# DSA attention: the last query tile's near mask is folded into its bias by GpSimd instead of being added in PSUM by TensorE

A Trainium2 kernel in raw Bass, reviewed for correctness before it was run.

## The reference

~~~python
import math
import jax
import jax.numpy as jnp
from jax import lax
import numpy as np
D_MODEL = 1024
BATCH = 1
SEQ = 512
DEPTH = 4
N_MIXERS = 3
N_HEADS = 16
HEAD_DIM = 64
Q_DIM = N_HEADS * HEAD_DIM
N_KV_HEADS = 4
GQA_GROUP = N_HEADS // N_KV_HEADS
WINDOW = 128
BLOCK = 128
GMLP_WIDTH = D_MODEL
GMLP_CHUNK = 128
GMLP_GROUPS = 8
GMLP_GROUP_DIM = GMLP_WIDTH // GMLP_GROUPS
KV_RANK = 128
IDX_HEADS = 8
IDX_DIM = 64
TOPK_MAX = 256
REL_BUCKETS = 32
REL_MAX_DIST = 128
D_FF = 2816
CONV_WIDTH = 3
EPS = 1e-6
SWA_IN = (N_HEADS + 2 * N_KV_HEADS) * HEAD_DIM
DSA_SPLITS = (Q_DIM, Q_DIM + KV_RANK, Q_DIM + KV_RANK + IDX_HEADS * IDX_DIM, Q_DIM + KV_RANK + IDX_HEADS * IDX_DIM + IDX_DIM)
DSA_IN = DSA_SPLITS[3] + IDX_HEADS
kernel_name = 'hybrid_swa_gmlp_dsa_convffn'
def rms_norm(x, g):
    xf = x.astype(jnp.float32)
    y = xf * lax.rsqrt(jnp.mean(xf * xf, axis=-1, keepdims=True) + EPS)
    return (y * g.astype(jnp.float32)).astype(x.dtype)
def layer_norm(x, g, b):
    xf = x.astype(jnp.float32)
    mu = jnp.mean(xf, axis=-1, keepdims=True)
    var = jnp.mean(jnp.square(xf - mu), axis=-1, keepdims=True)
    y = (xf - mu) * lax.rsqrt(var + EPS) * g.astype(jnp.float32) + b.astype(jnp.float32)
    return y.astype(x.dtype)
def rel_bucket(dist):
    max_exact = REL_BUCKETS // 2
    d = jnp.maximum(dist, 0)
    df = jnp.maximum(d, 1).astype(jnp.float32)
    large = max_exact + (jnp.log(df / max_exact) / math.log(REL_MAX_DIST / max_exact) * (REL_BUCKETS - max_exact)).astype(jnp.int32)
    large = jnp.minimum(large, REL_BUCKETS - 1)
    return jnp.where(d < max_exact, d, large)
def to_blocks(t):
    b, s = t.shape[:2]
    return jnp.moveaxis(t.reshape((b, s // BLOCK, BLOCK) + t.shape[2:]), 1, 0)
def from_blocks(t):
    nb, b = t.shape[:2]
    return jnp.moveaxis(t, 0, 1).reshape((b, nb * BLOCK) + t.shape[3:])
def swa_sink_attention(x, w_in, sinks, w_out, rel_bias):
    b, s, _ = x.shape
    nb = s // BLOCK
    q, k, v = jnp.split(x @ w_in, [Q_DIM, Q_DIM + N_KV_HEADS * HEAD_DIM], axis=-1)
    q = q.reshape(b, s, N_KV_HEADS, GQA_GROUP, HEAD_DIM)
    def with_prev(t):
        t = t.reshape(b, nb, BLOCK, N_KV_HEADS, HEAD_DIM)
        prev = jnp.pad(t, ((0, 0), (1, 0), (0, 0), (0, 0), (0, 0)))[:, :-1]
        return jnp.moveaxis(jnp.concatenate([prev, t], axis=2), 1, 0)
    kw, vw = with_prev(k), with_prev(v)
    q_pos = jnp.arange(BLOCK)[:, None] + BLOCK
    k_pos = jnp.arange(2 * BLOCK)[None, :]
    dist = q_pos - k_pos
    band = (dist >= 0) & (dist < WINDOW)
    first = (jnp.arange(nb) == 0)[:, None, None]
    mask = band[None] & ~(first & (k_pos < BLOCK)[None])
    bias = rel_bias[rel_bucket(dist)].astype(jnp.float32)
    bias = bias.reshape(BLOCK, 2 * BLOCK, N_KV_HEADS, GQA_GROUP).transpose(2, 3, 0, 1)
    sink = sinks.astype(jnp.float32).reshape(N_KV_HEADS, GQA_GROUP)[..., None, None]
    scale = HEAD_DIM ** -0.5
    def block_attn(args):
        qb, kb, vb, mb = args
        sc = jnp.einsum('bqkgd,bskd->bkgqs', qb, kb).astype(jnp.float32) * scale + bias
        sc = jnp.where(mb, sc, -jnp.inf)
        m = jnp.maximum(jnp.max(sc, axis=-1, keepdims=True), sink)
        p = jnp.exp(sc - m)
        p = p / (jnp.sum(p, axis=-1, keepdims=True) + jnp.exp(sink - m))
        return jnp.einsum('bkgqs,bskd->bqkgd', p.astype(vb.dtype), vb)
    o = lax.map(block_attn, (to_blocks(q), kw, vw, mask))
    return from_blocks(o).reshape(b, s, Q_DIM) @ w_out
def chunked_gmlp(x, w_in, ln_g, ln_b, w_s, b_s, w_out):
    b, s, _ = x.shape
    nc = s // GMLP_CHUNK
    u, v = jnp.split(jax.nn.gelu(x @ w_in), 2, axis=-1)
    v = layer_norm(v, ln_g, ln_b).reshape(b, nc, GMLP_CHUNK, GMLP_GROUPS, GMLP_GROUP_DIM)
    causal = jnp.tril(jnp.ones((GMLP_CHUNK, GMLP_CHUNK), dtype=bool))
    ws = jnp.where(causal, w_s, jnp.zeros_like(w_s))
    mixed = jnp.einsum('gts,bnsgc->bntgc', ws, v) + b_s.T[:, :, None]
    return (u * mixed.reshape(b, s, GMLP_WIDTH)) @ w_out
def dsa_attention(x, w_in, kv_norm_g, kidx_norm_g, w_uk, w_uv, w_out, rel_bias):
    b, s, _ = x.shape
    top_k = min(TOPK_MAX, s // 4)
    q, c_kv, q_idx, k_idx, w_idx = jnp.split(x @ w_in, list(DSA_SPLITS), axis=-1)
    q = q.reshape(b, s, N_HEADS, HEAD_DIM)
    c_kv = rms_norm(c_kv, kv_norm_g)
    q_abs = jnp.einsum('bshd,rhd->bshr', q, w_uk)
    q_idx = q_idx.reshape(b, s, IDX_HEADS, IDX_DIM)
    k_idx = rms_norm(k_idx, kidx_norm_g)
    w_idx = w_idx * (IDX_HEADS ** -0.5 * IDX_DIM ** -0.5)
    key_pos = jnp.arange(s)
    scale = HEAD_DIM ** -0.5
    def block(args):
        n, qa, qi, wi = args
        q_pos = n * BLOCK + jnp.arange(BLOCK)
        sc = jax.nn.relu(jnp.einsum('bqhd,bsd->bqhs', qi, k_idx))
        sc = jnp.einsum('bqh,bqhs->bqs', wi, sc).astype(jnp.float32)
        sc = jnp.where(key_pos[None, :] <= q_pos[:, None], sc, -jnp.inf)
        _, idx = lax.top_k(sc, top_k)
        c_sel = jax.vmap(lambda c, i: c[i])(c_kv, idx)
        dist = q_pos[None, :, None] - idx
        bias = jnp.moveaxis(rel_bias[rel_bucket(dist)], -1, 1).astype(jnp.float32)
        logits = jnp.einsum('bqhr,bqkr->bhqk', qa, c_sel).astype(jnp.float32) * scale + bias
        logits = jnp.where((dist >= 0)[:, None], logits, -jnp.inf)
        p = jax.nn.softmax(logits, axis=-1).astype(c_sel.dtype)
        return jnp.einsum('bhqk,bqkr->bqhr', p, c_sel)
    nb = s // BLOCK
    o_lat = from_blocks(lax.map(block, (jnp.arange(nb), to_blocks(q_abs), to_blocks(q_idx), to_blocks(w_idx))))
    o = jnp.einsum('bshr,rhd->bshd', o_lat, w_uv).reshape(b, s, Q_DIM)
    return o @ w_out
def conv_ffn(x, w_up, conv_w, conv_b, w_down):
    h = x @ w_up
    ch = h.shape[-1]
    h = lax.conv_general_dilated(h, conv_w[:, None, :], window_strides=(1,), padding=((CONV_WIDTH - 1, 0),), dimension_numbers=('NWC', 'WIO', 'NWC'), feature_group_count=ch) + conv_b
    gate, val = jnp.split(h, 2, axis=-1)
    return (jax.nn.silu(gate) * val) @ w_down
def setup_inputs(seed: int = 0) -> dict:
    key = jax.random.key(seed)
    ks = list(jax.random.split(key, 128))
    def nrm(shape, scale):
        return jax.random.normal(ks.pop(), shape, jnp.float32) * scale
    def gain(n):
        return 1.0 + nrm((n,), 0.02)
    inp = {}
    inp['x'] = nrm((BATCH, SEQ, D_MODEL), 1.0)
    inp['rel_bias'] = nrm((REL_BUCKETS, N_HEADS), 0.5)
    for i in range(DEPTH):
        p = 'l%d_' % i
        inp[p + 'norm_pre_mix'] = gain(D_MODEL)
        inp[p + 'norm_post_mix'] = gain(D_MODEL)
        kind = i % N_MIXERS
        if kind == 0:
            inp[p + 'attn_w_in'] = nrm((D_MODEL, SWA_IN), D_MODEL ** -0.5)
            inp[p + 'attn_sinks'] = nrm((N_HEADS,), 0.5)
            inp[p + 'attn_w_out'] = nrm((Q_DIM, D_MODEL), Q_DIM ** -0.5)
        elif kind == 1:
            inp[p + 'gmlp_w_in'] = nrm((D_MODEL, 2 * GMLP_WIDTH), D_MODEL ** -0.5)
            inp[p + 'gmlp_ln_g'] = gain(GMLP_WIDTH)
            inp[p + 'gmlp_ln_b'] = nrm((GMLP_WIDTH,), 0.02)
            inp[p + 'gmlp_w_s'] = nrm((GMLP_GROUPS, GMLP_CHUNK, GMLP_CHUNK), GMLP_CHUNK ** -0.5)
            inp[p + 'gmlp_b_s'] = 1.0 + nrm((GMLP_GROUPS, GMLP_CHUNK), 0.02)
            inp[p + 'gmlp_w_out'] = nrm((GMLP_WIDTH, D_MODEL), GMLP_WIDTH ** -0.5)
        else:
            inp[p + 'dsa_w_in'] = nrm((D_MODEL, DSA_IN), D_MODEL ** -0.5)
            inp[p + 'dsa_kv_norm'] = gain(KV_RANK)
            inp[p + 'dsa_kidx_norm'] = gain(IDX_DIM)
            inp[p + 'dsa_w_uk'] = nrm((KV_RANK, N_HEADS, HEAD_DIM), KV_RANK ** -0.5)
            inp[p + 'dsa_w_uv'] = nrm((KV_RANK, N_HEADS, HEAD_DIM), KV_RANK ** -0.5)
            inp[p + 'dsa_w_out'] = nrm((Q_DIM, D_MODEL), Q_DIM ** -0.5)
        inp[p + 'norm_pre_ffn'] = gain(D_MODEL)
        inp[p + 'norm_post_ffn'] = gain(D_MODEL)
        inp[p + 'ffn_w_up'] = nrm((D_MODEL, 2 * D_FF), D_MODEL ** -0.5)
        inp[p + 'ffn_conv_w'] = nrm((CONV_WIDTH, 2 * D_FF), CONV_WIDTH ** -0.5)
        inp[p + 'ffn_conv_b'] = nrm((2 * D_FF,), 0.02)
        inp[p + 'ffn_w_down'] = nrm((D_FF, D_MODEL), D_FF ** -0.5)
    return inp
def reference(x, rel_bias,
              l0_norm_pre_mix, l0_norm_post_mix, l0_attn_w_in, l0_attn_sinks, l0_attn_w_out,
              l0_norm_pre_ffn, l0_norm_post_ffn, l0_ffn_w_up, l0_ffn_conv_w, l0_ffn_conv_b, l0_ffn_w_down,
              l1_norm_pre_mix, l1_norm_post_mix, l1_gmlp_w_in, l1_gmlp_ln_g, l1_gmlp_ln_b, l1_gmlp_w_s, l1_gmlp_b_s, l1_gmlp_w_out,
              l1_norm_pre_ffn, l1_norm_post_ffn, l1_ffn_w_up, l1_ffn_conv_w, l1_ffn_conv_b, l1_ffn_w_down,
              l2_norm_pre_mix, l2_norm_post_mix, l2_dsa_w_in, l2_dsa_kv_norm, l2_dsa_kidx_norm, l2_dsa_w_uk, l2_dsa_w_uv, l2_dsa_w_out,
              l2_norm_pre_ffn, l2_norm_post_ffn, l2_ffn_w_up, l2_ffn_conv_w, l2_ffn_conv_b, l2_ffn_w_down,
              l3_norm_pre_mix, l3_norm_post_mix, l3_attn_w_in, l3_attn_sinks, l3_attn_w_out,
              l3_norm_pre_ffn, l3_norm_post_ffn, l3_ffn_w_up, l3_ffn_conv_w, l3_ffn_conv_b, l3_ffn_w_down):
    mixers = [
        (l0_attn_w_in, l0_attn_sinks, l0_attn_w_out),
        (l1_gmlp_w_in, l1_gmlp_ln_g, l1_gmlp_ln_b, l1_gmlp_w_s, l1_gmlp_b_s, l1_gmlp_w_out),
        (l2_dsa_w_in, l2_dsa_kv_norm, l2_dsa_kidx_norm, l2_dsa_w_uk, l2_dsa_w_uv, l2_dsa_w_out),
        (l3_attn_w_in, l3_attn_sinks, l3_attn_w_out),
    ]
    norms = [
        (l0_norm_pre_mix, l0_norm_post_mix, l0_norm_pre_ffn, l0_norm_post_ffn),
        (l1_norm_pre_mix, l1_norm_post_mix, l1_norm_pre_ffn, l1_norm_post_ffn),
        (l2_norm_pre_mix, l2_norm_post_mix, l2_norm_pre_ffn, l2_norm_post_ffn),
        (l3_norm_pre_mix, l3_norm_post_mix, l3_norm_pre_ffn, l3_norm_post_ffn),
    ]
    ffns = [
        (l0_ffn_w_up, l0_ffn_conv_w, l0_ffn_conv_b, l0_ffn_w_down),
        (l1_ffn_w_up, l1_ffn_conv_w, l1_ffn_conv_b, l1_ffn_w_down),
        (l2_ffn_w_up, l2_ffn_conv_w, l2_ffn_conv_b, l2_ffn_w_down),
        (l3_ffn_w_up, l3_ffn_conv_w, l3_ffn_conv_b, l3_ffn_w_down),
    ]
    for i in range(DEPTH):
        pre_mix, post_mix, pre_ffn, post_ffn = norms[i]
        h = rms_norm(x, pre_mix)
        kind = i % N_MIXERS
        if kind == 0:
            m = swa_sink_attention(h, *mixers[i], rel_bias)
        elif kind == 1:
            m = chunked_gmlp(h, *mixers[i])
        else:
            m = dsa_attention(h, *mixers[i], rel_bias)
        x = x + rms_norm(m, post_mix)
        x = x + rms_norm(conv_ffn(rms_norm(x, pre_ffn), *ffns[i]), post_ffn)
    return x
_drawn_inputs = setup_inputs
def setup_inputs(seed=0):
    import zlib
    import numpy as np
    out = dict(_drawn_inputs(seed))
    spreads = {}
    factors = {'l0_attn_sinks': 2.736,
     'l1_gmlp_ln_g': 3.302,
     'l1_gmlp_ln_b': 3.334,
     'l1_gmlp_b_s': 2.727,
     'l1_norm_post_ffn': 2.734,
     'l2_norm_post_mix': 5.353,
     'l2_dsa_kv_norm': 5.234,
     'l2_norm_pre_ffn': 5.07,
     'l2_norm_post_ffn': 7.042,
     'l2_ffn_conv_b': 4.846,
     'l3_norm_pre_mix': 6.759,
     'l3_norm_post_mix': 31.069,
     'l3_attn_sinks': 50.724,
     'l3_norm_pre_ffn': 22.154,
     'l3_norm_post_ffn': 42.908,
     'l3_ffn_conv_b': 21.685}
    for name, (base, spread) in spreads.items():
        noise = np.random.default_rng([zlib.crc32(name.encode()), seed]).standard_normal(out[name].shape)
        drawn = base * np.exp(spread * noise) if base else spread * noise
        out[name] = jnp.asarray(drawn.astype(out[name].dtype))
    for name, factor in factors.items():
        out[name] = (out[name] * factor).astype(out[name].dtype)
    return out
~~~

## The kernel before

This version passed the check below.

Parts that the change does not touch are left out, as marked.

~~~python
import math
from contextlib import ExitStack
import numpy as np
import concourse.bass as bass
from concourse import mybir
P = 128
D = 1024
SEQ = 512
DEPTH = 4
KT = D // P
TT = SEQ // P
HEADS = 16
HD = 64
KV_HEADS = 4
PAIRS = HEADS // 2
FF = 2816
FFT = FF // P
GROUPS = 8
IDX_HEADS = 8
IDX_IN = P + HD + IDX_HEADS
TOPK = 128
BUCKETS = 32
MAX_DIST = 128
EPS = 1e-6
RING = 4
RAW = 4
AHEAD = RING
KINDS = [i % 3 for i in range(DEPTH)]
IN_SLABS = {0: 12, 1: 16, 2: 16}
OUT_SLABS = D // P
UP_SLABS = 2 * FFT
LAYER_SLABS = [IN_SLABS[k] + OUT_SLABS + UP_SLABS + FFT for k in KINDS]
BASE = [sum(LAYER_SLABS[:i]) for i in range(DEPTH)]
SLABS = sum(LAYER_SLABS)
UNITS = PAIRS * TT
DOUBLES = UNITS // 2
ATT = {0: 0, 2: 1, 3: 2}
MASKED = -1.0e30
FUTURE = -1.0e38
TAKEN = -3.0e38
REV = 384
# ... lines 42 to 55 left out
def build(nc, slabs, x_in, gains, conv, sinks, rel_bias, onehot, wsT, ln_g, ln_b, b_s, kv_g, kidx_g, out):
    f32, f32r, bf16 = mybir.dt.float32, mybir.dt.float32r, mybir.dt.bfloat16
    ALU = mybir.AluOpType
    ACT = mybir.ActivationFunctionType
    AX = mybir.AxisListType
    bias_dram = [nc.dram_tensor(f"bias_dram{t}", [P, HEADS, 2 * P], f32, kind="Internal").ap() for t in range(2)]
    bias_rows = nc.dram_tensor("bias_rows", [HEADS, 2 * REV], f32, kind="Internal").ap()
    with ExitStack() as ctx:
        def sb(name, shape, dt=f32):
            return ctx.enter_context(nc.sbuf_tensor(name, shape, dt))
        def sem(name):
            return ctx.enter_context(nc.semaphore(name))
# ... lines 68 to 105 left out
        ps = ctx.enter_context(nc.psum_tensor("ps", [P, 8, SEQ], f32))
# ... lines 107 to 126 left out
        m_done = sem("m_done")
        squared = sem("squared")
        post_rt = sem("post_rt")
        post_r = sem("post_r")
        post_y = sem("post_y")
        x_new = sem("x_new")
        tail_ms = sem("tail_ms")
        tail_z = sem("tail_z")
        pre_rt = sem("pre_rt")
        pre_r = sem("pre_r")
        xn_made = sem("xn_made")
        xn_T = sem("xn_T")
        h_hi_made = sem("h_hi_made")
        h_made = sem("h_made")
        tap2 = sem("tap2")
        tap1 = sem("tap1")
        tap0 = sem("tap0")
        silu_done = sem("silu_done")
        gated = sem("gated")
        a_hi_made = sem("a_hi_made")
        a_made = sem("a_made")
        kv_ready = sem("kv_ready")
        q_ev = sem("q_ev")
        at_scores = sem("at_scores")
        at_tail = sem("at_tail")
        at_added = sem("at_added")
        at_exp = sem("at_exp")
        at_recip = sem("at_recip")
        at_norm = sem("at_norm")
        at_pT = sem("at_pT")
        at_pT_ev = [sem(f"at_pT_ev{i}") for i in range(2)]
        at_values = sem("at_values")
        at_o_ev = sem("at_o_ev")
        sw_scores = sem("sw_scores")
        sw_added = sem("sw_added")
        sw_sink = sem("sw_sink")
        sw_exp = sem("sw_exp")
        sw_recip = sem("sw_recip")
        sw_norm = sem("sw_norm")
        sw_pT = sem("sw_pT")
        sw_pT_ev = sem("sw_pT_ev")
        sw_merged = sem("sw_merged")
        sw_parted = sem("sw_parted")
        sw_values = sem("sw_values")
        sw_last_ev = sem("sw_last_ev")
        sw_o_ev = sem("sw_o_ev")
        v_ev = sem("v_ev")
        bn1 = sem("bn1")
        bn2 = sem("bn2")
        bn_ms = sem("bn_ms")
        bn_rt = sem("bn_rt")
        bn_r = sem("bn_r")
        ln1 = sem("ln1")
        ln2 = sem("ln2")
        ln_done = sem("ln_done")
# ... lines 182 to 206 left out
        K_AT, Q_AT, QI_AT, SC_AT, KI_AT = 8, 16, 0, 4, 7
        WS = act[:, 8:10, :].rearrange("p a (g t) -> p (a g) t", t=P)
        LNG = act[:, 10:12, :]
        LNB = act[:, 12:14, :]
        BS = act[:, 14:16, :].rearrange("p a (g t) -> p (a g) t", t=P)
        U_AT = 16
        EXTRA = 3
        AFTER_POOL = {}
# ... lines 215 to 217 left out
        EARLY = 4
        SQUARES = TT + 2 * TT * (2 * DEPTH - 1) + TT - 1
        EARLY_TILES = {}
# ... lines 221 to 225 left out
        flat_act_r = act_r.rearrange("p a b -> p (a b)")
        early_raw = bias.rearrange("p h s -> p (h s)").rearrange("p (j d) -> p j d", j=EARLY)
        def passed(c):
            return sum(n <= c for n in EARLY_TILES)
# ... lines 230 to 233 left out
        def early_made(c):
            n = max(b for b in EARLY_TILES if b <= c)
            return EARLY * (passed(n) - 1) + c - n + 1
        def weight_pair(part, n):
            if early(n):
                b = max(b for b in EARLY_TILES if b <= n)
                start = SEQ * EARLY_TILES[b][(n - b) // 2] + 2 * D * part
                return flat_act_r[:, start:start + 2 * D].rearrange("p (s d) -> p s d", s=2)
            return (w_hi, w_lo)[part][:, n % RING:n % RING + 2, :]
        def weight(part, c):
            if early(c):
                n = max(b for b in EARLY_TILES if b <= c)
                return weight_pair(part, c - (c - n) % 2)[:, (c - n) % 2, :]
            return (w_hi, w_lo)[part][:, c % RING, :]
        def input_places(c, tiles):
            if c >= tiles - 4:
                return h_hi[:, c - tiles + 4, :], h_lo[:, c - tiles + 4, :]
            return a_hi[:, c % 2, :], a_lo[:, c % 2, :]
        def two(ap):
            return ap.rearrange("p (a b) -> p a b", a=2)
        def toks(t):
            return slice(t * P, (t + 1) * P)
        flat_work = work.rearrange("p a b -> p (a b)")
        AT_OUT = 6
        AT_LAG, AT_VALUES_LAG = 3, 4
        AT_SET = 10 * P
        flat_act = act.rearrange("p a b -> p (a b)")
        AT_A_HI = {2 * c + 6: c for c in range(OUT_SLABS)}
        AT_A_LO = {2 * c + 7: c for c in range(OUT_SLABS)}
        AT_FILL = {DOUBLES: (0, (0, 1)), DOUBLES + 1: (0, (2, 3)), DOUBLES + 2: (1, (0, 1)), DOUBLES + 3: (1, (2, 3))}
        AT_LAST_QUERY = {0: range(0, 3), 1: range(3, 6), 2: range(6, KT)}
        def at_tiles(d):
            return ((3, 0), (2, 1))[d % 2]
        def at_places(flat, start, d, i):
            first, second = ((t + 1) * P for t in at_tiles(d))
            start, w = (start, first) if i == 0 else (start + 2 * first, second)
            return flat[:, start:start + 2 * w].rearrange("p (e c) -> p e c", e=2)
        def at_scored(d, i):
            return at_places(flat_act, AT_SET * (d % 3), d, i)
        def at_probs_T(d, i):
            return at_places(flat_work, AT_SET * (d % 3), d, i)
        IDX_STEPS = (TT - 1) * IDX_HEADS // 2
        CHOOSING = slice(P, SEQ)
        IDX_FILL = {1: ((4, 2, 6),), 3: ((4, 6, 8), (5, 0, 2)), 5: ((5, 2, 4),), 8: ((5, 4, 8),)}
        mask = g_pre[:, 0:(TT - 1) * SEQ // 2].bitcast(bf16).rearrange("p (t c) -> p t c", c=SEQ)
        def idx_step(i):
            return i // (TT - 1), i % (TT - 1) + 1
        SW_Q, SW_OUT, SW_OUT_LAST, SW_PT = 4, 6, 5, 7
        SW_SPLIT = PAIRS - 2
        keep_cur = same_tile[:, :].bitcast(mybir.dt.int32)
        def window(b):
            return [t for t in (b - 1, b) if t >= 0]
        def tiles_of(d):
            return 2 * (d % 2), 2 * (d % 2) + 1
        def width(b):
            return len(window(b)) * P
        def sw_pair(d):
            start = 4 * (P + 1) * (d % 4)
            return flat_work[:, start:start + 4 * (P + 1)].rearrange("p (b e c) -> p b e c", b=2, e=2)
        def sw_scored(d, i):
            return sw_pair(d)[:, i, :, :]
        def sw_own(d):
            start = 16 * (P + 1) + SEQ * (d % 3)
            return flat_work[:, start:start + SEQ].rearrange("p (b e c) -> p b e c", b=2, e=2)
        def sw_previous(d):
            return vbuf[:, d % 3, SEQ // 2:SEQ // 2 + SEQ].rearrange("p (b e c) -> p b e c", b=2, e=2)
        def sw_scores_of(d):
            bank = 2 * (d % 2)
            return ps[:, bank:bank + 2, :]
# ... lines 303 to 310 left out
        def _(sp):
# ... lines 312 to 338 left out
            for L, kind in enumerate(KINDS):
# ... lines 340 to 345 left out
                else:
                    if L == 0:
                        ring_slabs(EARLY, EARLY + RAW)
                        sp.wait_ge(rows_out, 32)
                        sp.dma_start(bias[:, :, :], bias_dram[0]).then_inc(bias_in, 16)
                        ring_slabs(EARLY + RAW, EARLY + 2 * RAW)
                        sp.dma_start(conv_sb[:, :, :, :], conv).then_inc(consts_in, 16)
# ... lines 353 to 357 left out
                    else:
                        sp.wait_ge(at_added, 2 * DOUBLES)
                    early_slabs(n1)
                if L + 1 < DEPTH:
# ... lines 362 to 370 left out
        def _(pool):
            pool.memset(ident[:, :], 0.0).then_inc(consts_made, 1)
            pool.memset(ident16[:, :], 0.0).then_inc(consts_made, 1)
            pool.memset(eps[:, :], EPS).then_inc(consts_made, 1)
            pool.memset(same_tile[:, :], 1.0).then_inc(consts_made, 1)
            pool.wait_ge(consts_made, 4)
            for m in (ident, ident16):
                pool.affine_select(out=m[:, :], in_=m[:, :], compare_op=ALU.not_equal, fill=1.0, base=0,
                                   pattern=[[-1, P]], channel_multiplier=1).then_inc(consts_made, 1)
            pool.affine_select(out=same_tile[:, :], in_=same_tile[:, :], compare_op=ALU.is_ge, fill=0.0, base=0,
                               pattern=[[-1, P]], channel_multiplier=1).then_inc(consts_made, 1)
            def mask_bias(a):
                pool.wait_ge(bias_in, 16 * (a + 1))
                cur = bias[:, :, P:2 * P]
                pool.affine_select(out=cur, in_=cur, compare_op=ALU.is_ge, fill=MASKED, base=0,
                                   pattern=[[0, HEADS], [-1, P]], channel_multiplier=1).then_inc(bias_ready, 1)
            def swa_probs(L):
                s, a = ATT[L] // 2, ATT[L]
                D0 = DOUBLES * s
                def sink_columns(d):
                    m = d // 2
                    pool.tensor_copy(sw_pair(d)[:, :, :, P], nsink[:, s, 2 * m:2 * m + 2].unsqueeze(1).to_broadcast([P, 2, 2]))\
                        .then_inc(sw_sink, 1)
                def part(d):
                    first = 1 if d % 2 == 0 else 0
                    own, previous = (places[:, first:2, :, :].rearrange("p b e c -> p (b e) c")
                                     for places in (sw_own(d), sw_previous(d)))
                    pool.wait_ge(sw_pT_ev, D0 + d + 1)
                    if d >= 3:
                        pool.wait_ge(sw_values, D0 + d - 2)
                    pool.affine_select(out=previous, in_=own, compare_op=ALU.is_gt, fill=0.0, base=0,
                                       pattern=[[0, 2 * (2 - first)], [-1, P]], channel_multiplier=1).then_inc(sw_parted, 1)
                    pool.affine_select(out=own, in_=own, compare_op=ALU.is_ge, fill=0.0, base=0,
                                       pattern=[[0, 2 * (2 - first)], [1, P]], channel_multiplier=-1).then_inc(sw_parted, 1)
                pool.wait_ge(nsink_made, 1)
                pool.wait_ge(q_ev, PAIRS * a + 1)
                def normalise(d):
                    b = tiles_of(d)[0]
                    pool.wait_ge(sw_recip, D0 + d + 1)
                    probs = sw_pair(d)[:, :, :, 0:P]
                    pool.tensor_tensor(probs, probs, rden[:, b:b + 2, :].unsqueeze(3).to_broadcast([P, 2, 2, P]), ALU.mult)\
                        .then_inc(sw_norm, 1)
                    if d + 4 < DOUBLES:
                        sink_columns(d + 4)
                for d in range(4):
                    sink_columns(d)
                for m in range(PAIRS + 1):
                    if m >= 1:
                        part(2 * m - 2)
                        part(2 * m - 1)
                    if m < PAIRS:
                        normalise(2 * m)
                        normalise(2 * m + 1)
            def at_probs(n):
                for d in range(DOUBLES):
                    pool.wait_ge(at_recip, d + 1)
                    for i, b in enumerate(at_tiles(d)):
                        j, probs = 2 * (d % 2) + i, at_scored(d, i)
                        pool.tensor_tensor(probs, probs, rden[:, j, :].unsqueeze(2).to_broadcast([P, 2, (b + 1) * P]),
                                           ALU.mult).then_inc(at_norm, 1)
                    if d in (5, 7):
                        split_lo(n + 16 + d // 2, n + 17 + d // 2)
            def split_lo(n, end):
                pool.wait_ge(lo_made, made(n) - 1)
                for c in range(n, end):
                    pool.wait_ge(hi_made, made(c))
                    pool.tensor_tensor(w_lo[:, c % RING, :], raw[:, c % RAW, :], w_hi[:, c % RING, :].bitcast(f32),
                                       ALU.subtract).then_inc(lo_made, 1)
            for L, kind in enumerate(KINDS):
                if kind == 1:
                    pool.wait_ge(layer_in, 64)
                    pool.affine_select(out=WS, in_=WS, compare_op=ALU.is_ge, fill=0.0, base=0,
                                       pattern=[[0, GROUPS], [1, P]], channel_multiplier=-1).then_inc(ws_masked, 1)
                elif kind == 0:
                    mask_bias(ATT[L])
                if kind == 2:
                    for b in range(1, TT):
                        pool.wait_ge(isc_sum, 2 * (IDX_STEPS - TT + 1 + b))
                        last = act[:, SC_AT + b - 1, toks(b)]
                        pool.affine_select(out=last, in_=last, compare_op=ALU.is_ge, fill=FUTURE, base=0,
                                           pattern=[[-1, P]], channel_multiplier=1).then_inc(isc_causal, 1)
                    split_lo(BASE[L] + 8, BASE[L] + 14)
                    mask_bias(ATT[L])
# ... lines 454 to 459 left out
        def _(sc):
            squares = [0]
            def split_hi(c, i=0):
                if isinstance(i, int) and c + 4 * i >= SLABS:
                    return
                sc.wait_ge(raw_in[c % RAW], 64 // RAW * i + 16 * (c // RAW + 1 - passed(c)))
# ... lines 466 to 468 left out
            def split_early(c):
                n = max(b for b in EARLY_TILES if b <= c)
                sc.wait_ge(early_in[c - n], 16 * passed(n))
                sc.activation(weight(0, c), early_raw[:, c - n, :], ACT.Copy).then_inc(early_hi, 1)
# ... lines 473 to 482 left out
            def load_bias(L):
                sc.wait_ge(early_lo, EARLY * passed(BASE[L]))
                sc.wait_ge(rows_out, 48)
                sc.dma_start(bias[:, :, :], bias_dram[1 if KINDS[L] == 2 else 0]).then_inc(bias_in, 16)
            def spread_rows(table):
                sc.wait_ge(rows_out, 16)
                rows = bass.AP(bias_rows.tensor, REV * table + P - 1, [[2 * REV, HEADS], [-1, P], [1, 2 * P]])
                sc.dma_start(bias_dram[table].rearrange("q h s -> h q s"), rows).then_inc(rows_out, 16)
            def norms(k, n):
                post, pre = k > 0, k < 2 * DEPTH
                def root(places, source, column, done):
                    if squares[0]:
                        sc.wait_ge(squared, squares[0])
                    sc.activation(places, source, ACT.Square, accum_out=ss[:, column:column + 1]).then_inc(squared, 1)
                    squares[0] += 1
                    sc.wait_ge(squared, squares[0])
                    sc.activation(rt[:, column:column + 1], ss[:, column:column + 1], ACT.Sqrt,
                                  bias=eps[:, 0:1], scale=1.0 / D).then_inc(done, 1)
                def root_post(t):
                    if t < TT - 1:
# ... lines 503 to 544 left out
                for stage, number in order:
# ... lines 546 to 550 left out
                    if k == 0 and stage is hi and number == 0:
                        sc.wait_ge(rows_sb, 1)
                        sc.dma_start(bias_rows, flat_act[0:HEADS, D:D + 2 * REV]).then_inc(rows_out, 16)
                    if k == 0 and stage is split_hi and number == n + 3:
                        spread_rows(0)
# ... lines 556 to 587 left out
            def attention(L):
# ... lines 589 to 598 left out
                def exps(d):
                    for i in range(2):
                        j, scored = 2 * (d % 2) + i, at_scored(d, i)
                        sc.wait_ge(at_added, 2 * d + i + 1)
                        for e in range(2):
                            last = sc.activation(scored[:, e, :], scored[:, e, :], ACT.Exp, bias=negm[:, j, e:e + 1],
# ... lines 605 to 763 left out
            def ffn_up(L, n0):
                def pair(c, i=0):
                    par = c % 2
                    n = 4 * i + (n0 + 2 * c)
                    for e in range(2):
# ... lines 769 to 773 left out
                        sc.activation(work[:, par, e * SEQ:(e + 1) * SEQ], ps[:, 2 * par + e, :], ACT.Identity,
                                      bias=conv_sb[:, L, t, 3:4], scale=conv_sb[:, L, t, 2:3]).then_inc(tap2, 1)
                    split_hi(n0 + 2 * c + AHEAD, i)
                    sc.wait_ge(tap0, 4 * i + (UP_SLABS * L + 2 * c + 1))
# ... lines 778 to 787 left out
            sc.dma_start(rb_sb[:, :], rel_bias).then_inc(rows_in, 16)
            sc.dma_start(flat_act[0:BUCKETS, 0:2 * REV], onehot).then_inc(rows_in, 16)
            sc.wait_ge(consts_made, 7)
            sc.activation(rt[:, 15:16], eps[:, 0:1], ACT.Sqrt)
# ... lines 792 to 824 left out
        def _(ve):
# ... lines 826 to 838 left out
            def norms(k, n):
# ... lines 840 to 845 left out
                def y(t):
# ... lines 847 to 851 left out
                    ve.scalar_tensor_tensor(two(work[:, 0, :]), ps[:, 2 * t:2 * t + 2, :], rinv[:, t:t + 1],
                                            two(g_post[:, :]), ALU.mult, ALU.mult).then_inc(post_y, 1)
                def add(t):
                    ve.wait_ge(post_y, p0 + t + 1)
                    ve.tensor_tensor(x[:, t, :], x[:, t, :], work[:, 0, :], ALU.add).then_inc(x_new, 1)
                def norm(t):
                    ve.wait_ge(pre_rt, q0 + t + 1)
# ... lines 859 to 868 left out
                def last_tile():
                    t = TT - 1
                    ve.wait_ge(squared, SQUARES + 1)
                    ve.tensor_scalar(ms[:, t:t + 1], ss[:, t:t + 1], 1.0 / D, EPS, ALU.mult, ALU.add).then_inc(tail_ms, 1)
                    ve.wait_ge(x_new, p0 + t)
                    for half in range(2):
# ... lines 875 to 880 left out
                    for half in range(2):
                        ve.wait_ge(tail_z, half + 1)
                        cols = slice(half * SEQ, (half + 1) * SEQ)
                        ve.scalar_tensor_tensor(x[:, t, cols], work[:, 0, cols], rinv[:, t:t + 1], x[:, t, cols],
                                                ALU.mult, ALU.add).then_inc(x_new, 1)
                if not post:
                    order = (norm, 0), (norm, 1), (split_lo, n), (lo, 0), (lo, 1), (split_lo, n + 1), (split_lo, n + 2), \
# ... lines 888 to 893 left out
                for stage, t in order:
                    stage(t)
                if not pre:
                    last_tile()
            def down(n0, tiles, a0, first=False):
# ... lines 899 to 916 left out
                    a_part(c)
                n = n0 + tiles
                for j in range(2):
                    if n < SLABS:
                        split_early(n + 2 * j)
                        split_early(n + 2 * j + 1)
                    split_lo(n - 2 + j)
            def attention(L):
                n, a = BASE[L], ATT[L]
                nw = n + IN_SLABS[2]
                def scored(d, i):
                    m, near, b = d // 2, 2 * P, at_tiles(d)[i]
                    j, w, places = 2 * (d % 2) + i, (b + 1) * P, at_scored(d, i)
                    tail = max(w - near, 0)
                    if d >= AT_LAG:
                        ve.wait_ge(at_pT, 2 * (d - AT_LAG) + 2)
                    ve.wait_ge(at_scores, 2 * d + i + 1)
                    if tail:
                        for e in range(2):
                            ve.tensor_tensor_reduce(
                                places[:, e, 0:tail], ps[:, 2 * i + e, 0:tail], mask[:, b - 1, 0:tail],
                                scale=-1.0, scalar=3.0e38, op0=ALU.add, op1=ALU.min,
                                accum_out=mx[:, j, e:e + 1]).then_inc(at_tail, 1)
                    for e in range(2):
                        h = 2 * m + e
                        if tail:
                            ve.wait_ge(at_tail, 2 * d + e + 1)
                        last = ve.tensor_tensor_reduce(
                            places[:, e, tail:w], ps[:, 2 * i + e, tail:w], bias[:, h, near - (w - tail):near],
                            scale=-1.0, scalar=mx[:, j, e:e + 1] if tail else 3.0e38, op0=ALU.add, op1=ALU.min,
                            accum_out=negm[:, j, e:e + 1])
                    last.then_inc(at_added, 1)
                def recip(d):
                    j = 2 * (d % 2)
                    ve.wait_ge(at_exp, d + 1)
                    if d >= 2:
                        ve.wait_ge(at_norm, 2 * (d - 1))
                    ve.reciprocal(rden[:, j:j + 2, :], den[:, j:j + 2, :]).then_inc(at_recip, 1)
                def evac_pT(d):
                    w = (at_tiles(d)[1] + 1) * P
                    ve.wait_ge(at_pT, 2 * d + 2)
                    if d >= 3:
                        ve.wait_ge(at_values, d - 2)
                    ve.tensor_copy(at_probs_T(d, 1), ps[:, 7, 0:2 * w].rearrange("p (e c) -> p e c", e=2))\
                      .then_inc(at_pT_ev[1], 1)
                def evac_o(d):
                    tiles = slice(0, TT, 3) if d % 2 == 0 else slice(1, 3)
                    ve.wait_ge(at_values, d + 1)
                    ve.tensor_copy(act[:, Q_AT + d // 2, :].rearrange("p (t c) -> p t c", c=P)[:, tiles, :],
                                   ps[:, AT_OUT, :].rearrange("p (t c) -> p t c", c=P)[:, tiles, :]).then_inc(at_o_ev, 1)
                def a_part(c):
                    hi, lo = sw_outputs(c)
                    ve.wait_ge(a_hi_made, 30 * L + c + 1)
                    ve.tensor_tensor(lo, act[:, Q_AT + c, :], hi.bitcast(f32), ALU.subtract).then_inc(a_made, 1)
                ve.wait_ge(bias_ready, BIAS_READY[a])
                ve.wait_ge(mask_made, TT - 1)
                for d in range(DOUBLES + AT_VALUES_LAG + 2):
                    if AT_LAG < d < DOUBLES + AT_LAG:
# ... lines 975 to 993 left out
            def swa_mix(L):
# ... lines 995 to 1023 left out
                def evac_o(m):
                    ve.wait_ge(sw_values, D0 + 2 * m + 2)
                    if m < SW_SPLIT:
                        ve.wait_ge(sw_last_ev, SW_SPLIT * s + m + 1)
                        ve.tensor_tensor(act[:, m, :], act[:, m, :], ps[:, SW_OUT, :], ALU.add).then_inc(sw_o_ev, 1)
                    else:
                        ve.tensor_copy(act[:, m, :], ps[:, SW_OUT, :]).then_inc(sw_o_ev, 1)
# ... lines 1031 to 1076 left out
            def gmlp_in(L):
# ... lines 1078 to 1090 left out
                ve.wait_ge(bn2, 1)
                ve.tensor_scalar(ms[:, 8:8 + TT], bnag[:, :, 1], 1.0, EPS, ALU.mult, ALU.add).then_inc(bn_ms, 1)
                ve.wait_ge(bn_rt, 1)
                ve.reciprocal(rinv[:, 8:8 + TT], rt[:, 8:8 + TT]).then_inc(bn_r, 1)
# ... lines 1095 to 1105 left out
                for t in range(TT):
                    ve.wait_ge(ln2, t + 1)
                    ve.tensor_tensor(two(vbuf[:, t, :]), two(vbuf[:, t, :]), LNB, ALU.add).then_inc(ln_done, 1)
                split_lo(n + 11 + AHEAD)
                for g in range(GROUPS):
                    tmp = work[:, 0, SEQ * (g % 2):SEQ * (g % 2) + SEQ]
                    ve.wait_ge(mix_done, g + 1)
                    ve.tensor_tensor(tmp.rearrange("p (n t) -> p n t", t=P),
                                     ps[:, 4 + g % 4, :].rearrange("p (n t) -> p n t", t=P),
                                     BS[:, g:g + 1, :].to_broadcast([P, TT, P]), ALU.add).then_inc(mix_b, 1)
                    ve.wait_ge(mix_b, g + 1)
                    ve.wait_ge(u_ev, g + 1)
# ... lines 1118 to 1124 left out
            def dsa_in(L):
# ... lines 1126 to 1132 left out
                ve.tensor_scalar(ms[:, 8:12], ss[:, 8:12], 1.0 / P, EPS, ALU.mult, ALU.add)
                ve.tensor_scalar(ms[:, 12:16], ss[:, 12:16], 1.0 / HD, EPS, ALU.mult, ALU.add).then_inc(ix_ms, 1)
                ve.tensor_scalar(wi[:, :, :], pin[:, :, P + HD:P + HD + IDX_HEADS],
                                 IDX_HEADS ** -0.5 * HD ** -0.5, None, ALU.mult)
# ... lines 1137 to 1168 left out
                for k in range(rounds):
                    for b in range(1, TT):
                        if k:
                            ve.wait_ge(top_rep, (k - 1) * (TT - 1) + b)
                        else:
                            ve.wait_ge(isc_causal, b)
                        ve.max(top8[:, b - 1, :], act[:, SC_AT + b - 1, 0:(b + 1) * P]).then_inc(top_max, 1)
                    for b in range(1, TT):
                        score = act[:, SC_AT + b - 1, 0:(b + 1) * P]
                        ve.wait_ge(top_max, k * (TT - 1) + b)
                        ve.match_replace(score, top8[:, b - 1, :], score, TAKEN).then_inc(top_rep, 1)
                for b in reversed(range(1, TT)):
                    ve.wait_ge(top_rep, (rounds - 1) * (TT - 1) + b)
                    ve.tensor_scalar(mask[:, b - 1, 0:(b + 1) * P], act[:, SC_AT + b - 1, 0:(b + 1) * P],
                                     0.5 * (FUTURE + TAKEN), MASKED, ALU.is_gt, ALU.mult).then_inc(mask_made, 1)
            def ffn_up(L, n0):
                def pair(c, i=0):
                    par = c % 2
                    u0 = 4 * i + (UP_SLABS * L + 2 * c)
                    for tap, done, before, sh in ((1, tap1, tap2, 1), (0, tap0, tap1, 2)):
                        for e in range(2):
# ... lines 1190 to 1192 left out
                            ve.scalar_tensor_tensor(y, ps[:, 2 * par + e, 0:SEQ - sh], conv_sb[:, L, t, tap:tap + 1], y,
                                                    ALU.mult, ALU.add).then_inc(done, 1)
                    split_lo(n0 + 2 * c + AHEAD, i)
                    ve.wait_ge(silu_done, 2 * i + (FFT * L + c + 1))
# ... lines 1197 to 1226 left out
        def _(pe):
            def forward(c, i, bank, part=range(KT), cols=slice(0, SEQ)):
                s = c % RING
                if part[0] == 0:
# ... lines 1231 to 1333 left out
            def norms_and(k, n, kinds):
                def part(g, half):
                    for e in range(2):
# ... lines 1337 to 1339 left out
                        if g == half == 0:
                            pe.wait_ge(h_made, TT * k + (1 if kinds[0] and e == 0 else 2))
                        if half == 0 and e == 1 and k > 0:
                            transposes(k, 2 + g)
# ... lines 1344 to 1365 left out
            def norms_and_latents(k, n):
# ... lines 1367 to 1375 left out
                pe.wait_ge(early_lo, early_made(n + 2))
                forward_columns(n + 2, 2, slice(CHOOSING.start, 3 * P))
                latents(3)
                forward_columns(n + 2, 2, slice(3 * P, SEQ))
                pe.wait_ge(early_lo, early_made(n + 3))
                forward_columns(n + 3, 3, CHOOSING)
# ... lines 1382 to 1384 left out
                for x_part, w, begin, end in ((hi, w_hi, c == 0, False), (hi, w_lo, False, False),
                                              (lo, w_hi, False, c == OUT_SLABS - 1)):
                    for half in range(2):
                        last = pe.matmul(ps[:, 2 * t + half, :], x_part, w[:, s, half * SEQ:(half + 1) * SEQ],
                                         start=begin, stop=end)
                return last
            def out_arrived(L, nw, c):
                pe.wait_ge(a_made, 30 * L + c + 1)
                pe.wait_ge(lo_made, made(nw + c))
            def out_rest(L, nw, k):
                for t in range(TT):
                    for c in range(4, OUT_SLABS):
                        if t == 0:
                            out_arrived(L, nw, c)
                        last = out_block(nw, c, t)
                        if t == TT - 1:
                            last.then_inc(w_used, 1)
                        if c == OUT_SLABS - 3 and t >= 2:
                            transposes(k, t - 2)
                    if t < TT - 1:
                        last.then_inc(m_done, 1)
            def attention(L, k):
                n, a = BASE[L], ATT[L]
                nw = n + IN_SLABS[2]
                def scores(d):
                    m = d // 2
                    pe.wait_ge(q_ev, PAIRS * a + m + 1)
                    if d < 2:
                        pe.wait_ge(mask_made, 1 if d == 0 else TT - 1)
                    if d == 0:
                        pe.wait_ge(kvp_ev, 16)
                    for i, b in enumerate(at_tiles(d)):
                        near = slice(max(b - 1, 0) * P, (b + 1) * P)
                        if d >= 1:
                            pe.wait_ge(at_added, 2 * (d - 1) + i + 1)
                        if b > 0:
                            for e in range(2):
                                pe.matmul(ps[:, 2 * i + e, near], ident16[:, :], mask[:, b - 1, near], start=True, stop=False)
                    for i, b in enumerate(at_tiles(d)):
                        far, near = slice(0, max(b - 1, 0) * P), slice(max(b - 1, 0) * P, (b + 1) * P)
                        for e in range(2):
                            rows = slice(HD * e, HD * e + HD)
                            for keys in (far, near) if b > 1 else (near,):
                                last = pe.matmul(ps[:, 2 * i + e, keys], act[rows, Q_AT + m, toks(b)],
                                                 act[rows, K_AT + m, keys], start=b == 0, stop=keys is near)
                        last.then_inc(at_scores, 1)
                def transposes_of(d):
                    for i, b in enumerate(at_tiles(d)):
                        w = (b + 1) * P
                        if d == 0 and i == 1:
                            pe.wait_ge(q_ev, PAIRS * (a + 1))
                        pe.wait_ge(at_norm, 2 * d + i + 1)
                        if d >= 1:
                            pe.wait_ge(at_pT_ev[i], d)
                        for e in range(2):
                            for t in range(b + 1):
                                o = ps[:, 4 + e, toks(t)] if i == 0 else ps[:, 7, e * w + t * P:e * w + (t + 1) * P]
                                last = pe.transpose(o, at_scored(d, i)[:, e, toks(t)], ident[:, :])
                        last.then_inc(at_pT, 1)
                def values(d):
                    if d >= 1:
                        pe.wait_ge(at_o_ev, d)
                    for i, b in enumerate(at_tiles(d)):
                        pe.wait_ge(at_pT_ev[i], d + 1)
                        for t in range(b + 1):
                            for e in range(2):
                                h = 2 * (d // 2) + e
                                last = pe.matmul(ps[HD * e:HD * e + HD, AT_OUT, toks(b)], vbuf[:, t, HD * h:HD * h + HD],
                                                 at_probs_T(d, i)[:, e, toks(t)], start=t == 0, stop=t == b)
                    last.then_inc(at_values, 1)
                for d in range(DOUBLES + AT_VALUES_LAG):
                    if AT_LAG <= d < DOUBLES + AT_LAG:
# ... lines 1457 to 1465 left out
                    if d in AT_FILL:
                        t, slabs_of = AT_FILL[d]
                        pe.wait_ge(at_added, 2 * DOUBLES - 1 + t)
                        for c in slabs_of:
                            out_arrived(L, nw, c)
# ... lines 1471 to 1630 left out
            def dsa_in(L):
# ... lines 1632 to 1641 left out
                for i in range(IDX_STEPS):
                    p, b = idx_step(i)
                    pe.wait_ge(qi_ev, max(p + 1, min(i, 1) + 1))
                    if i >= 2:
                        pe.wait_ge(isc_relu, i - 1)
# ... lines 1647 to 1727 left out
BIAS_READY = [1, 2, 3]
# ... lines 1729 to 1771 left out
def kernel(**inputs):
# ... lines 1773 to 1776 left out
    args = [nc.dram_tensor(n, a.shape, mybir.dt.from_np(a.dtype), kind="ExternalInput").ap() for n, a in arrays.items()]
    out = nc.dram_tensor("out", (1, SEQ, D), mybir.dt.float32, kind="ExternalOutput").ap()
# ... lines 1779 to 1782 left out
~~~

## The change

For query tile 3 the top-k mask over the nearest 256 keys is no longer injected into PSUM with an identity matmul. GpSimd adds it to each head's bias once per head pair, into two free 256-column strips (`AT_NEAR`), and VectorE uses the strip in place of the bias. TensorE can then score tile 3 with one 512-key matmul per head, and can score the first step before the top-k mask exists. A new semaphore, `at_near_made`, hands the strips from GpSimd to VectorE, and `at_added` hands them back.

~~~diff
--- before.py
+++ after.py
@@ -150,8 +150,9 @@
         at_scores = sem("at_scores")
         at_tail = sem("at_tail")
         at_added = sem("at_added")
         at_exp = sem("at_exp")
+        at_near_made = sem("at_near_made")
         at_recip = sem("at_recip")
         at_norm = sem("at_norm")
         at_pT = sem("at_pT")
         at_pT_ev = [sem(f"at_pT_ev{i}") for i in range(2)]
@@ -271,8 +272,9 @@
         def at_scored(d, i):
             return at_places(flat_act, AT_SET * (d % 3), d, i)
         def at_probs_T(d, i):
             return at_places(flat_work, AT_SET * (d % 3), d, i)
+        AT_NEAR = [flat[:, 3 * AT_SET:3 * AT_SET + 2 * P] for flat in (flat_act, flat_work)]
         IDX_STEPS = (TT - 1) * IDX_HEADS // 2
         CHOOSING = slice(P, SEQ)
         IDX_FILL = {1: ((4, 2, 6),), 3: ((4, 6, 8), (5, 0, 2)), 5: ((5, 2, 4),), 8: ((5, 4, 8),)}
         mask = g_pre[:, 0:(TT - 1) * SEQ // 2].bitcast(bf16).rearrange("p (t c) -> p t c", c=SEQ)
@@ -421,9 +423,20 @@
                     if m < PAIRS:
                         normalise(2 * m)
                         normalise(2 * m + 1)
             def at_probs(n):
+                def near(m):
+                    if m == 0:
+                        pool.wait_ge(mask_made, 1)
+                    else:
+                        pool.wait_ge(at_added, 4 * m - 3)
+                    for e in range(2):
+                        pool.tensor_tensor(AT_NEAR[e], bias[:, 2 * m + e, :], mask[:, TT - 2, 2 * P:4 * P], ALU.add)\
+                            .then_inc(at_near_made, 1)
+                near(0)
                 for d in range(DOUBLES):
+                    if d % 2 == 0 and d + 2 < DOUBLES:
+                        near(d // 2 + 1)
                     pool.wait_ge(at_recip, d + 1)
                     for i, b in enumerate(at_tiles(d)):
                         j, probs = 2 * (d % 2) + i, at_scored(d, i)
                         pool.tensor_tensor(probs, probs, rden[:, j, :].unsqueeze(2).to_broadcast([P, 2, (b + 1) * P]),
@@ -940,10 +953,13 @@
                     for e in range(2):
                         h = 2 * m + e
                         if tail:
                             ve.wait_ge(at_tail, 2 * d + e + 1)
+                        if b == TT - 1:
+                            ve.wait_ge(at_near_made, 2 * m + e + 1)
                         last = ve.tensor_tensor_reduce(
-                            places[:, e, tail:w], ps[:, 2 * i + e, tail:w], bias[:, h, near - (w - tail):near],
+                            places[:, e, tail:w], ps[:, 2 * i + e, tail:w],
+                            AT_NEAR[e] if b == TT - 1 else bias[:, h, near - (w - tail):near],
                             scale=-1.0, scalar=mx[:, j, e:e + 1] if tail else 3.0e38, op0=ALU.add, op1=ALU.min,
                             accum_out=negm[:, j, e:e + 1])
                     last.then_inc(at_added, 1)
                 def recip(d):
@@ -1408,26 +1424,27 @@
                 nw = n + IN_SLABS[2]
                 def scores(d):
                     m = d // 2
                     pe.wait_ge(q_ev, PAIRS * a + m + 1)
-                    if d < 2:
-                        pe.wait_ge(mask_made, 1 if d == 0 else TT - 1)
+                    if d == 1:
+                        pe.wait_ge(mask_made, TT - 1)
                     if d == 0:
                         pe.wait_ge(kvp_ev, 16)
                     for i, b in enumerate(at_tiles(d)):
                         near = slice(max(b - 1, 0) * P, (b + 1) * P)
                         if d >= 1:
                             pe.wait_ge(at_added, 2 * (d - 1) + i + 1)
-                        if b > 0:
+                        if 0 < b < TT - 1:
                             for e in range(2):
                                 pe.matmul(ps[:, 2 * i + e, near], ident16[:, :], mask[:, b - 1, near], start=True, stop=False)
                     for i, b in enumerate(at_tiles(d)):
-                        far, near = slice(0, max(b - 1, 0) * P), slice(max(b - 1, 0) * P, (b + 1) * P)
+                        far, near, whole = slice(0, max(b - 1, 0) * P), slice(max(b - 1, 0) * P, (b + 1) * P), slice(0, (b + 1) * P)
+                        alone = b in (0, TT - 1)
                         for e in range(2):
                             rows = slice(HD * e, HD * e + HD)
-                            for keys in (far, near) if b > 1 else (near,):
+                            for keys in (whole,) if alone or b == 1 else (far, near):
                                 last = pe.matmul(ps[:, 2 * i + e, keys], act[rows, Q_AT + m, toks(b)],
-                                                 act[rows, K_AT + m, keys], start=b == 0, stop=keys is near)
+                                                 act[rows, K_AT + m, keys], start=alone, stop=keys is not far)
                         last.then_inc(at_scores, 1)
                 def transposes_of(d):
                     for i, b in enumerate(at_tiles(d)):
                         w = (b + 1) * P
~~~

## The check

The check is the build for the chip, then a run in the instruction-level simulator with its race detector on. The run must end, and the outputs must be finite and agree with the reference within bounds. The ways it can end:

A. it passes
B. a data race: two accesses to the same memory (SBUF, PSUM or DRAM) that nothing orders, a PSUM bank conflict among them
C. a semaphore race: a wait that different increments can meet, or an increment or clear that is not ordered with a wait and can change what the wait sees
D. deadlock or hang: instructions wait on each other for ever, whether the build finds the cycle, the simulator stops, or the run times out
E. NaN or inf turns up in an output or on the way
F. wrong values: finite, but they differ from the reference by more than the check allows
G. a read of memory that was never written or still holds another tile's data, or an access out of bounds
H. the build refuses the kernel: no space, an operand or instruction that the hardware rules do not allow, or a check of the builder such as low-precision accumulation
I. the chip stops the program with an error

## The review, before the run

**Strips.** `AT_SET` is 1280, so three sets end at column 3840 and `AT_NEAR` takes 3840..4096. In `flat_act` that is the right half of tile 7 (`KI_AT`), just below `K_AT = 8`. The index-score reads of it finish before the last `top_rep`, which the first `mask_made` follows. In `flat_work` the strip fits if `work` is four rows of 1024. Row width 1024 and the existing 3840 columns imply that, though its allocation is hidden.

**Counts.** `near(0)` runs before the loop and `near(1)`..`near(7)` at d = 0, 2, ..., 12. That gives 16 increments of `at_near_made`. VectorE waits for `2 * m + e + 1`, at most 16. Safe.

**Reuse of a strip.** `near(m)` waits for `at_added >= 4m - 3`, which is tile 3 of step 2(m-1). That increment sits on the e = 1 reduce, after the e = 0 reduce on the same queue. It also orders the write after the previous write. Safe.

**Deadlock.** `near(m)` runs at GpSimd step 2m-2 and needs only `scored(2m-2, 0)`, less than the `at_recip` wait that follows it. `scored(2m)` already waited for the transposes of step 2m-3, so `recip(2m-3)` must precede it. The `split_lo` calls at d = 5 and 7 now gate `scored(8)` and `scored(10)`, one step earlier than before. ScalarE's matching `split_hi` is hidden, so a small doubt remains.

**PSUM.** Tile 3 writes one 512-column bank per head with start and stop both true. Tile 1 has one accumulating matmul over exactly the masked 256 columns. Tile 2 keeps far and near, and `keys is not far` equals the old `keys is near`. TensorE's d = 0 no longer waits for `mask_made`. Banks 0 to 3 then rely on `q_ev`, `kvp_ev >= 16` and the eviction engine's order after its index relus. This is plausible, but the evictions are hidden.

**Later overwrites.** `early_slabs(n1)` overwrites `bias` only after `at_added` 32, and VectorE has by then waited for all 16 near products. A reload of `g_pre` must already follow the tail reads of step 15. Safe.

**Numerics and shapes.** All three operands are [128, 256]. Selected keys add 0 to the bias. Others become about -1e30 or -2e30, and their exponential is 0. fp32 plus bf16 into fp32 raises no concern.

**Least trusted place: the bias read in `near(0)`.** For this layer GpSimd writes `bias[:, :, P:2 * P]` in place in `mask_bias`, ending in `.then_inc(bias_ready, 1)`. Until now only VectorE read that result, after `ve.wait_ge(bias_ready, BIAS_READY[a])`. Now GpSimd reads `bias[:, 2 * m + e, :]` itself.

For m = 0 its only wait is `pool.wait_ge(mask_made, 1)`. VectorE makes that increment in `dsa_in`, before its own `bias_ready` wait in `attention`. It therefore says nothing about the affine_select having completed. Later pairs are covered, because their `at_added` wait comes after VectorE has seen `bias_ready`.

Program order on one engine is evidently not treated as enough here. GpSimd waits on its own `consts_made` between memset and affine_select. VectorE waits on its own `at_tail`, `top_max` and `post_y`, and ScalarE on its own `squared`. The Trainium skill's GPSIMD Engine Reference says that completion does not hold back the next Pool instruction. It names stale reads only for partitions another core wrote, and these accesses stay within their partitions, so silicon may forgive this one. A detector that demands a semaphore for a same-engine read after write would report it. The repair would be `pool.wait_ge(bias_ready, BIAS_READY[ATT[L]])` before `near(0)`. Six hidden lines after `mask_bias` could contain such a wait, but nothing in the old code needed one.

Chances: A 35%, B 50%, C 2%, D 6%, E 1%, F 2%, G 1%, H 2%, I 1%.

Forecast: B

## The result

The version failed with a data race.

~~~text
RaceCondition: Single-core race (core 0)
READ(bias) without proper synchronization with prior op WRITE(bias) which is Pool instruction #88, but this READ is only synchronized with Pool instructions through #87.
Prior Instruction I-762 :  PL TensorScalarAffineSelect out=[dt.float32@bias_set+128:[[4096, 128], [256, 16], [1, 128]]] in=[R[Pool_val_-246811958_763], dt.float32@bias_set+128:[[4096, 128], [256, 16], [1, 128]]] base=0 pattern=[[0, 16], [-1, 128]] channel_multiplier=1 compare_op=AluOpType.is_ge fill_value=nan  update:S[bias_ready]++1
Current Instruction I-775 :  PL TensorTensor wait:S[mask_made]>=1 out=[dt.float32@act_set+3840:[[12288, 128], [1, 256]]] in=[dt.float32@bias_set:[[4096, 128], [1, 256]], dt.bfloat16@g_pre_set+1280:[[2048, 128], [1, 256]]] op=AluOpType.add  update:S[at_near_made]++1
~~~

## The repair

A later version passed the same check. Against the failing version:

~~~diff
--- before.py
+++ after.py
@@ -420,18 +420,19 @@
                     if m >= 1:
                         part(2 * m - 2)
                         part(2 * m - 1)
                     if m < PAIRS:
                         normalise(2 * m)
                         normalise(2 * m + 1)
             def at_probs(n):
                 def near(m):
                     if m == 0:
+                        pool.wait_ge(bias_ready, BIAS_READY[1])
                         pool.wait_ge(mask_made, 1)
                     else:
                         pool.wait_ge(at_added, 4 * m - 3)
                     for e in range(2):
                         pool.tensor_tensor(AT_NEAR[e], bias[:, 2 * m + e, :], mask[:, TT - 2, 2 * P:4 * P], ALU.add)\
                             .then_inc(at_near_made, 1)
                 near(0)
                 for d in range(DOUBLES):
                     if d % 2 == 0 and d + 2 < DOUBLES:
~~~

## Why

The change gives GpSimd a new job. `near(m)` reads `bias[:, 2 * m + e, :]`, adds the mask and writes a strip of `AT_NEAR`. For this layer the same engine has just rewritten half of each row of `bias`. `mask_bias` takes `cur = bias[:, :, P:2 * P]`, runs an in-place `affine_select` on it and ends with `.then_inc(bias_ready, 1)`.

The report's operands name both instructions.
- **Prior instruction.** It writes `bias_set+128` with steps `[256, 16], [1, 128]`, which is columns 128 to 255 of all 16 heads, and it updates `bias_ready`.
- **Current instruction.** It reads `bias_set` with `[1, 256]`, which is all 256 columns of head 0, and `g_pre_set+1280`. The mask operand `mask[:, TT - 2, 2 * P:4 * P]` starts at 2 * 512 + 256 = 1280. It writes `act_set+3840`, which is `3 * AT_SET`, so it is the e = 0 product of `near(0)`.

The two overlap on head 0's columns 128 to 255.

The only wait attached to the reader is `mask_made >= 1`. VectorE increments `mask_made` at the end of `dsa_in`, after the top-k rounds. VectorE's own `ve.wait_ge(bias_ready, BIAS_READY[a])` comes later, in `attention`. So the first `mask_made` carries no knowledge that the `affine_select` has completed.

The checker counts this exactly: the write is Pool instruction #88 and the read is synchronised only through #87. Standing later in GpSimd's own program is not counted as order.

The old kernel did not expose this. There the masked bias was read by VectorE, behind its `bias_ready` wait. The change moved tile 3's read of the bias to the producing engine, and for m = 0 that read got the mask's wait but not the bias's.

The repair is one line, `pool.wait_ge(bias_ready, BIAS_READY[1])`, before the `mask_made` wait in the m = 0 branch. `ATT[2]` is 1 and `BIAS_READY` is `[1, 2, 3]`, so it waits for 2. `mask_bias` runs once each for layers 0, 2 and 3, in that order, so the second increment is layer 2's `affine_select`.

The increment is attached to the writing instruction, so waiting for it waits for the write. This supplies the missing order and does not merely quiet the check. It cannot lock: the increment comes from an instruction earlier in GpSimd's program, which needs only `bias_in`.

One wait is enough for the whole loop. The e = 1 product of `near(0)` and every later `near(m)` follow it on the same engine. The pairs from m = 1 on were ordered already, because `at_added` rises only after VectorE has passed `bias_ready`. The `mask_made` wait stays necessary, since it orders the other operand: `reversed(range(1, TT))` makes row `TT - 2` first.

The diff contains nothing but this line, and the version with it passed. The rest of the change, namely the `at_near_made` handshake, the whole-row matmul for tile 3 and the dropped `mask_made` wait at d = 0, is therefore not the cause.

The evidence does not settle by what path the reader is ordered behind Pool #87.

## On a chip

Harm on the chip is not shown. The Trainium skill's GPSIMD Engine Reference says that a Pool instruction's completion does not hold back the next one, and reports stale reads where a different core wrote the partitions; here every core reads back its own 16 partitions, a case that page does not report as failing. If the read did overtake the write, head 0's strip could take in columns 128 to 255 without the `MASKED` fill. The mask added there already holds `MASKED` for every key not taken, and with `TOPK` 128 and at least 385 causal keys per query in tile 3 that should include the future keys, so the output might not change; no run above shows either.

## The review in hindsight

The review found the fault and forecast the right letter. Its deciding step was to ask what the one wait in front of `near(0)` proves: "VectorE makes that increment in `dsa_in`, before its own `bias_ready` wait in `attention`." That separates the mask's semaphore from the bias's.

It then read the kernel's habit of waiting on its own semaphores (`consts_made`, `at_tail`, `squared`) as a sign that program order on one engine would not be accepted. The tool message confirms that reading.

It also limited the fault to m = 0, by showing that the `at_added` wait covers later pairs, and proposed a wait of the same value as the repair's. It held open that left-out lines might already contain the wait, and gave B only 50%. Nothing in the shown code could have closed that doubt.

## What to carry to other kernels

When work moves from one engine to another, list every operand of the moved instruction, find the last writer of each, and check that some wait in front of it follows that writer's completion. A wait that covers one operand need not cover another. Moving a read onto the engine that produced the data does not remove the need for a wait: this checker reported a same-engine read after write on GpSimd. Look hardest at the first trip, because later trips may be ordered through another engine's semaphore while the first is not.
